# A change to a kernel

A Trainium2 kernel in raw Bass. Each change is traced through the code before it is run; then its result is given, and at the end why.

## The inputs

From the reference program:

~~~python
D_MODEL = 1024
BATCH = 1
SEQ = 512
DEPTH = 1
CTX_LEN = 256
GRID_W = 64
RET_W = D_MODEL // 2
RET_HEADS = 4
RET_HEAD_DIM = RET_W // RET_HEADS
FOURIER_W = D_MODEL - RET_W
FOURIER_GROUPS = 4
FOURIER_GROUP_DIM = FOURIER_W // FOURIER_GROUPS
MIX_W = RET_W + FOURIER_W
IN_W = 4 * RET_W + FOURIER_W
D_FF = ((8 * D_MODEL // 3 + 127) // 128) * 128
CONV_WIDTH = 3
CHUNK = 128
ROPE_BASE = 10000.0
NORM_EPS = 1e-6
N_MOD = 6
CONV_WIDTH_2 = D_MODEL // 2
CONV_KERNEL = 31
N_HEADS = 8
HEAD_DIM = 64
ATT_WIDTH = N_HEADS * HEAD_DIM
N_BRANCH = 2
D_FF_2 = -(-8 * D_MODEL // (3 * 256)) * 256
IN_COLS = 2 * CONV_WIDTH_2 + 3 * ATT_WIDTH + N_BRANCH * D_MODEL
Q_BLOCK = 128
EPS = 1e-6
_drawn_inputs = setup_inputs
def setup_inputs(seed=0):
    out = dict(first_inputs(seed))
    for name, value in second_inputs(seed + 1).items():
        if name != "x":
            out[name + "_2"] = value
    return out
def setup_inputs(seed=0):
    import zlib
    import numpy as np
    out = dict(_drawn_inputs(seed))
    spreads = {}
    factors = {'conv_b': 5.012,
     'pre_mix_g_2': 5.974,
     'post_mix_g_2': 6.766,
     'pre_ffn_g_2': 16.84,
     'post_ffn_g_2': 29.122,
     'conv_b_2': 8.0,
     'conv_ln_g_2': 29.369,
     'conv_ln_b_2': 28.141}
    for name, (base, spread) in spreads.items():
        noise = np.random.default_rng([zlib.crc32(name.encode()), seed]).standard_normal(out[name].shape)
        drawn = base * np.exp(spread * noise) if base else spread * noise
        out[name] = __import__('jax').numpy.asarray(drawn.astype(out[name].dtype))
    for name, factor in factors.items():
        out[name] = (out[name] * factor).astype(out[name].dtype)
    return out
~~~

## The kernel

This version passes the check below. Parts that the changes do not touch are left out, as marked.

~~~python
from contextlib import ExitStack
import numpy as np
import concourse.bass as bass
from concourse import mybir
P = 128
D, L, LC = 1024, 512, 256
KT = D // P
TT, TC = L // P, LC // P
HEADS, HD = 4, 128
RET = HEADS * HD
GROUPS = 4
FF = ((8 * D // 3 + 127) // 128) * 128
FT = FF // P
ROW = 64
NH2, HD2 = 8, 64
CW = 512
CT = CW // P
TAPS = 31
EPS = 1e-6
CH = 2048
NEG = -1e30
C_Q, C_KV, C_F, C_DFT, C_G = 0, 2, 6, 9, (8, 10)
C_OUT = 11
C_UP = 15
C_DOWN = C_UP + FT
C_U = C_DOWN + 12
C_K2, C_V2, C_Q2, C_GATES = C_U + 4, C_U + 6, C_U + 8, C_U + 10
C_MERGE = C_GATES + 8
# ... lines 29 to 35 stand in the diff
STEPS_UP = 24
STEPS_DOWN = STEPS_UP + FT + 12
# ... lines 38 to 51 left out
B_O = B_MERGE + 16
B_UP2 = B_O + KT
# ... lines 54 to 57 left out
GATE_ORDER = (*range(12), "mean", 12, 13, "var", 14, 15)
HALVES = tuple(1 if j in (-1, 5, 10, 16) else 2 for j in range(-1, PAIRS + 1))
# ... lines 60 to 65 stand in the diff
HALF, FOLD = L // 2, L // 2 + 2
DFT_W = 4 * FOLD
DOWN_AT = (0, 8, 14, FT)
MIX_ORDER = (4, 0, 5, 1, 6, 7, 2, 3)
def build(nc, weights, ada, ada_later, x_t, ctx_t, vecs, rope, band, pos, csd, masks, sel, x_rows, gain_row, out):
    F, R = mybir.dt.float32, mybir.dt.float32r
    ALU, ACT = mybir.AluOpType, mybir.ActivationFunctionType
    mult, add, sub = ALU.mult, ALU.add, ALU.subtract
    stack = ExitStack()
    with stack:
        KB = 1024
# ... lines 77 to 82 left out
        def over(name, shape, at, dt=F):
            return nc.alloc_sbuf_tensor_at(name, shape, dt, offset=int(at))
        vec = fix("vec", [P, NV])
        ones = fix("ones", [P, P])
        csil = fix("csil", [P, KT])
        csil2 = fix("csil2", [P, KT])
        rstd = fix("rstd", [P, L])
        scratch = fix("scratch", [P, 2, L])
# ... lines 91 to 101 left out
        ysum, ybias, yscale = fix("ysum", [P, 2 * TT]), fix("ybias", [P, TT]), fix("yscale", [P, TT])
# ... lines 103 to 108 left out
        H0 = base[0]
        hH, hL = fix("hH", [P, KT, L], R), fix("hL", [P, KT, L], R)
        W_AT = base[0]
        raw, WH = fix("raw", [P, SLOTS, CH]), fix("WH", [P, SLOTS, CH], R)
        WL = over("WL", [P, SLOTS, CH], W_AT, R)
        HALF_AT = base[0]
        ada_half = fix("ada_half", [P, 2, ADA_W])
        U = base[0]
# ... lines 117 to 149 left out
        upper = over("upper", [P, 2, HALF], U + 68 * KB)
        middle = over("middle", [P, GROUPS], U + 67 * KB)
# ... lines 152 to 157 stand in the diff
        q2H, q2L = over("q2H", [P, 4, L], U + 16 * KB, R), over("q2L", [P, 4, L], U + 24 * KB, R)
        k2H, k2L = over("k2H", [P, 4, L], U + 32 * KB, R), over("k2L", [P, 4, L], U + 40 * KB, R)
        v2F = over("v2F", [P, TT, CW], U + 48 * KB)
        maskR = over("maskR", [P, 4, P], U + 56 * KB, R)
        gates, gates_k = over("gates", [P, 10, L], U + 58 * KB), over("gates_k", [P, 2, 4, L], U + 32 * KB)
        spH = over("spH", [P, 2, SP_W], U + 78 * KB, R)
        spL = over("spL", [P, 2, SP_W], U + 89 * KB, R)
        mgH, mgL = over("mgH", [P, KT, L], H0 + 16 * KB, R), over("mgL", [P, KT, L], U + 78 * KB, R)
        atF = over("atF", [P, 2, L], HALF_AT)
# ... lines 167 to 173 stand in the diff
        odd_sq, last_xy, sums = [], [], []
        for m, at in enumerate((U + 88 * KB, U + 88 * KB, U + 16 * KB, U + 88 * KB)):
# ... lines 176 to 179 left out
        bank = [stack.enter_context(nc.psum_tensor(f"bank{i}", [P, 512], F)) for i in range(8)]
        sems = {}
        class Sems:
            def __getattr__(self, name):
                if name not in sems:
                    sems[name] = stack.enter_context(nc.semaphore(name))
                return sems[name]
# ... lines 187 to 196 stand in the diff
            return 16 * c + (n + 1 if n < of - 1 else 16)
        def gate_buf(i):
            return gates[:, i, :] if i < 10 else gates_k[:, i % 2, (i - 10) // 2, :]
# ... lines 200 to 213 left out
        block = stack.enter_context(nc.Block())
        class Chain:
# ... lines 216 to 223 left out
            def link(self, ins):
                self.need(self.mark(ins))
        @block.sync
        def _(sp):
            sp.dma_start(vec[:, :], vecs).then_inc(s.vec_in, 16)
            for i in range(4):
                ks = slice(2 * i, 2 * i + 2)
                sp.dma_start(xT[:, ks, :], x_t[:, ks, :]).then_inc(x_in[i], 16)
            for i in range(ADA_FIRST):
                sp.dma_start(adaf[:, i, :], ada[i]).then_inc(adaf_in[i], 16)
                if i in (0, 2):
                    sp.dma_start(raw[:, i // 2, :], weights[i // 2]).then_inc(raw_in[i // 2], 16)
            sp.dma_start(raw[:, 2, :], weights[2]).then_inc(raw_in[2], 16)
            sp.dma_start(ctxT[:, :, :], ctx_t).then_inc(s.ctx_in, 16)
# ... lines 238 to 257 stand in the diff
            pool.dma_start(selT[:, :], sel).then_inc(s.sel_in, 16)
            nc.gpsimd.memset(csil_pair[:, :, :], 0.0).then_inc(s.const_set, 1)
            nc.gpsimd.memset(eps[:, :], EPS).then_inc(s.const_set, 1)
            nc.gpsimd.memset(ones[:, :], 1.0).then_inc(s.const_set, 1)
# ... lines 262 to 281 left out
            for q in range(4):
                pool.dma_start(gain_row.rearrange("(k q j) -> q k j", q=4, j=32)[q], gpT[32 * q:32 * q + KT, :])\
                    .then_inc(s.rows_out, 16)
            pool.wait_ge(s.rows_out, 64)
            pool.dma_start(gpB[:, :], gain_row.partition_broadcast(P)).then_inc(s.rows_in, 16)
            for k in range(KT):
                pool.wait_ge(s.turned, k + 2)
                blocks = xB[:, k % 4, :].rearrange("p (b j) -> p b j", j=32)
                for q in range(4):
                    at = slice(P * k + 32 * q, P * k + 32 * q + 32)
# ... lines 292 to 307 stand in the diff
                    A(hi[:, k, :], tmp[:, k % 4, 0:width], ACT.Identity, bias=shift(k)).then_inc(done_s, 1)
            def inverse_root(to, mean_of, scale, ready):
                own.link(A(to, mean_of, ACT.Ln, bias=eps[:, :], scale=scale))
                A(to, to, ACT.Exp, scale=-0.5).then_inc(ready, 1)
# ... lines 312 to 315 left out
            A(csil[:, :], v("c", 0, KT), ACT.Silu).then_inc(s.csil_ready, 1)
            A(csil_pair[:, :, 0], v("c", 0, KT), ACT.Silu).then_inc(s.pair_ready, 1)
# ... lines 318 to 379 left out
            for d in range(2):
                for h in range(HEADS):
                    A(zeta[:, d, h, :], v("mpos", d * TC, TC), ACT.Exp,
                      scale=lg[:, 0, d * HEADS + h:d * HEADS + h + 1]).then_inc(s.zeta_exp, 1)
# ... lines 384 to 401 left out
            def token_decays(h):
# ... lines 403 to 406 left out
                A(xi[:, 0, :], posT[:, :], ACT.Exp, scale=lg[:, 0, h:h + 1]).then_inc(s.xi_ready, 1)
                A(xi[:, 1, :], posT[:, :], ACT.Exp, scale=lg[:, 1, HEADS + h:HEADS + h + 1],
                  bias=lg[:, 2, HEADS + h:HEADS + h + 1]).then_inc(s.xi_ready, 1)
            def o_square(h):
# ... lines 411 to 420 stand in the diff
                    token_decays(0)
                    states_hi(1)
# ... lines 423 to 540 left out
            for t in range(FT):
# ... lines 542 to 544 left out
                for x, tmp in enumerate((tA, tB)):
                    act.wait_ge(s.mm_done, done(C_UP + t, x, 2))
                    A(tmp[:, j, :], bank[2 * (t % 3) + x][:, :], ACT.Identity, bias=v("cb", x * FT + t),
                      scale=v("cw", 2 * FT + x * FT + t)).then_inc(s.conv_mid, 1)
# ... lines 549 to 552 left out
                act.wait_ge(s.ffn_mul, t + 1)
                A(GH[:, t, :], tB[:, j, :], ACT.Copy).then_inc(s.ffn_hi, 1)
            down_phase(1, C_DOWN)
            next_norm(2, C_U)
            for i in range(4):
                if i in (1, 2):
                    split_hi(C_U + i + 2)
                act.wait_ge(s.mm_done, done(C_U + i, 1, 2))
                if i >= 2:
# ... lines 562 to 569 stand in the diff
                    c, n = c0 + i // 2, i % 2
                    if n == 0:
                        split_hi(c + 1)
# ... lines 573 to 575 left out
                    if c0 == C_K2:
                        A(k2H[:, i, :], bank[i][:, :], ACT.Copy).then_inc(ready, 1)
                    else:
                        A(q2H[:, i, :], bank[i][:, :], ACT.Copy, scale=HD2 ** -0.5).then_inc(ready, 1)
# ... lines 580 to 586 stand in the diff
                    act.wait_ge(s.z_done, 2 * p + e + 1)
                    if p:
                        act.wait_ge(s.sp_sum, 2 * p + e - 1)
                    A(sptmp[:, e, 0:w], bank[2 * (p % 2) + e][:, 0:w], ACT.Abs).then_inc(s.sp_step, 1)
                for e in range(2):
                    act.wait_ge(s.sp_step, 4 * p + e + 1)
                    A(sptmp[:, e, 0:w], sptmp[:, e, 0:w], ACT.Exp, scale=-1.0).then_inc(s.sp_step, 1)
# ... lines 594 to 616 left out
            for j in range(-1, PAIRS):
# ... lines 618 to 633 left out
                if j % 4 in (1, 2):
                    passed_hi(j)
# ... lines 636 to 643 stand in the diff
            act.wait_ge(s.ln_mul, CT)
            for k in range(CT):
                A(cacc[:, k, :], cacc[:, k, :], ACT.Silu, scale=v("lng", k), bias=v("lnb", k)).then_inc(s.c_silu, 1)
            for k in range(CT):
                act.wait_ge(s.c_silu, k + 1)
                A(cH[:, k, :], cacc[:, k, :], ACT.Copy).then_inc(s.c_hi, 1)
# ... lines 650 to 656 stand in the diff
            for p in range(4):
# ... lines 658 to 661 left out
                for n in (2 * p, 2 * p + 1):
                    act.wait_ge(s.mix_sum, GROUPS + n + 1)
                    A(mgH[:, n, :], scratch[:, 0, :], ACT.Copy).then_inc(s.mix_hi, 1)
# ... lines 665 to 667 left out
            for t in range(FT):
                j = t % 2
                if t:
                    split_hi(C_UP2 + t + 2)
# ... lines 672 to 701 stand in the diff
                for q in range(4):
                    at = slice(CH // 4 * q, CH // 4 * (q + 1))
                    TT_(WL[:, slot, at], raw[:, slot, at], WH[:, slot, at], sub)\
                        .then_inc(s.lo_part if q < 3 else s.lo_done, 1)
# ... lines 706 to 874 left out
            def cross(h):
# ... lines 876 to 880 left out
                TT_(scratch[:, 0, :], bank[3][:, :], xi[:, 1, :], mult).then_inc(s.cross_read, 1)
            def cross_sum(h):
                dve.wait_ge(s.cross_read, h + 1)
                own.link(TT_(comb[:, :], comb[:, :], scratch[:, 0, :], add))
            def o_add(h):
# ... lines 886 to 892 stand in the diff
                if i < TT * HEADS:
# ... lines 894 to 914 left out
            def half_sums(i):
                dve.wait_ge(s.f_edge, i + 1)
                b, to = bank[2 + i % 2], fold[:, i % 2, :, :]
# ... lines 918 to 1069 left out
            for t in range(FT):
# ... lines 1071 to 1085 left out
                TT_(tB[:, j, :], tA[:, j, :], tB[:, j, :], mult).then_inc(s.ffn_mul, 1)
                ada_steps(2 if t % 2 or t == 10 else 1)
                dve.wait_ge(s.ffn_hi, t + 1)
                TT_(GL[:, t, :], tB[:, j, :], GH[:, t, :], sub).then_inc(s.ffn_lo, 1)
# ... lines 1090 to 1092 left out
            down_phase(1, C_DOWN, B_DOWN, C_U)
            assert ada_next[0] == STEPS, ada_next
# ... lines 1095 to 1101 stand in the diff
                for _ in range(count):
                    o = conv_n[0]
# ... lines 1104 to 1108 left out
                    if shift == 0:
                        dve.wait_ge(s.bank_free, B_K2)
# ... lines 1111 to 1171 left out
            for j in range(-1, PAIRS):
# ... lines 1173 to 1176 left out
                else:
                    conv_taps(taps - 3)
# ... lines 1179 to 1185 stand in the diff
                if j + 1 < PAIRS:
                    softplus_sum(j + 1)
# ... lines 1188 to 1194 left out
                if j == 11:
                    assert conv_n[0] == TAPS * CT
# ... lines 1197 to 1203 stand in the diff
            head_pair(3)
            for k in range(CT):
                dve.wait_ge(s.c_hi, k + 1)
                TT_(cL[:, k, :], cacc[:, k, :], cH[:, k, :], sub).then_inc(s.c_lo, 1)
            for p in range(4):
                if p < 3:
                    split_lo(C_MERGE + p + 2)
                for x in range(2):
                    n = 2 * p + x
# ... lines 1213 to 1219 stand in the diff
                    TT_(scratch[:, 0, :], scratch[:, 0, :], scratch[:, 1, :], add).then_inc(s.mix_sum, 1)
                    dve.wait_ge(s.mix_hi, KT + n + 1)
                    TT_(mgL[:, n, :], scratch[:, 0, :], mgH[:, n, :], sub).then_inc(s.mix_lo, 1)
            out_phase(2, C_O, B_O, C_UP2)
            dve.wait_ge(s.const_set, 9)
# ... lines 1225 to 1260 stand in the diff
            def mm3(o, lh, ll, rh, rl, start, stop, skip=False):
                mm(o, lh, rh, start=start, stop=False, skip_group_check=skip)
                mm(o, lh, rl, start=False, stop=False, skip_group_check=skip)
                return mm(o, ll, rh, start=False, stop=stop, skip_group_check=skip)
            def have(c):
                pe.wait_ge(s.lo_done, c + 1)
            def wblock(c, k, a, b):
                slot = c % SLOTS
                return WH[:, slot, 256 * k + a:256 * k + b], WL[:, slot, 256 * k + a:256 * k + b]
            def project(o, c, n, src_h, src_l, ks, start=True, stop=True, ready=None):
                for x, (kb, k) in enumerate(ks):
                    if ready is not None:
                        pe.wait_ge(ready[0], ready[1] + x + 1)
                    wh, wl = wblock(c, kb, P * n, P * n + P)
                    ins = mm3(o, wh, wl, src_h[:, k, :], src_l[:, k, :], start and x == 0, stop and x == len(ks) - 1)
                return ins
            def project_pair(c, src_h, src_l, ks, ready, of, to=(0, 1)):
                for x, (kb, k) in enumerate(ks):
                    pe.wait_ge(ready[0], ready[1] + x + 1)
                    for n in range(2):
                        wh, wl = wblock(c, kb, P * n, P * n + P)
# ... lines 1282 to 1360 left out
            for p in range(2):
# ... lines 1362 to 1385 left out
                for tt in range(TC):
                    for k in range(KT):
                        pe.wait_ge(s.hc_lo, k + 1)
                        wh, wl = wblock(c, k, 0, 256)
                        ts = slice(P * tt, P * tt + P)
                        ins = mm3(bank[4 + tt][:, 0:256], hcH[:, k, ts], hcL[:, k, ts], wh, wl, k == 0, k == KT - 1)
                    ins.then_inc(s.mm_done, step(2 + tt, 4))
                slot, c = 1, C_KV + 2 * p + 1
                have(c)
                for b in range(3):
# ... lines 1396 to 1403 left out
                    for half in range(2):
                        hh, hl = (hH, hL) if b < 2 else (hcH, hcL)
                        tt = 2 * b + half if b < 2 else half
                        for k in range(KT):
                            wh, wl = wblock(c, k, 0, 256)
                            ts = slice(P * tt, P * tt + P)
                            ins = mm3(bank[b][:, 256 * half:256 * half + 256], hh[:, k, ts], hl[:, k, ts], wh, wl,
                                      k == 0, k == KT - 1)
                    ins.then_inc(s.mm_done, step(b, 3))
# ... lines 1413 to 1420 stand in the diff
                    h, j = divmod(i, TT)
                    if j == 0:
# ... lines 1423 to 1473 left out
            def tokens(g):
                slot = C_DFT % SLOTS
# ... lines 1476 to 1482 left out
                for part, o in enumerate((even, odd)):
                    for st in range(2):
                        at = slice(HALF * part + P * st, HALF * part + P * st + P)
                        ws = slice(FOLD * (2 * st + part), FOLD * (2 * st + part + 1))
# ... lines 1487 to 1502 left out
            features(1)
            have(C_DFT)
# ... lines 1505 to 1511 stand in the diff
            pe.wait_ge(s.f_sum, GROUPS)
            tokens(1)
# ... lines 1514 to 1642 left out
            for part in range(2):
                c, slot = C_V2 + part, (C_V2 + part) % SLOTS
                have(c)
                for i in range(TT):
                    if part == 0:
                        free(B_V2 + i)
                    for k in range(4):
                        ts, ws = slice(P * i, P * i + P), slice(CW * k, CW * k + CW)
# ... lines 1651 to 1658 left out
            def gate_free(q):
# ... lines 1660 to 1662 left out
                    return
                last = GATE_ORDER[q - 2]
# ... lines 1665 to 1673 stand in the diff
                halves_n[0] += 1
                q = GATE_ORDER.index(i)
# ... lines 1676 to 1681 left out
                if part:
                    ins.then_inc(s.mm_done, step(i % 2, 2))
                    if i in (11, 13):
# ... lines 1685 to 1691 stand in the diff
                if p == 0:
                    pe.wait_ge(s.bank_free, B_Q2 + 2)
                elif p == 1:
                    pe.wait_ge(s.bank_free, B_MERGE)
# ... lines 1696 to 1744 left out
            for p in range(4):
                have(C_MERGE + p)
                for x, y in ((0, 1), (1, 1), (0, 0), (1, 0)) if p == 0 else ((0, 1), (0, 0), (1, 1), (1, 0)):
                    if 2 * p + x >= 2:
                        free(B_MERGE + 4 * p + 2 * x + 1)
                    src = (cH, cL) if y == 0 else (q2H, q2L)
# ... lines 1751 to 1756 left out
            pe.wait_ge(s.bank_free, B_UP2)
            lead(C_UP2, (0, 2), 3 * KT)
            third(C_UP2 + 2, 4, 2)
            for t in range(3, FT):
                have(C_UP2 + t)
# ... lines 1762 to 1792 stand in the diff
def col(i, width=P):
    return slice(i * width, (i + 1) * width)
def weight_stream(w_in, w_out, w_up, w_down, w_in2, w_conv, w_att, w_o, w_ffn_in, w_ffn_out, dft):
    out = np.zeros((N_CHUNKS, P, CH), np.float32)
    def put(c, w, cols, at=0):
# ... lines 1798 to 1806 left out
    for p in range(4):
# ... lines 1808 to 1812 left out
        for j in range(3):
            rows = slice(DOWN_AT[j] * P, DOWN_AT[j + 1] * P)
# ... lines 1815 to 1844 left out
    masks = np.stack([np.eye(P), np.where(key >= query, NEG, 0.0), np.where(key >= query, -1.0, 0.0),
                      -np.ones((P, P))], 1).astype(f32)
# ... lines 1847 to 1857 left out
    rope, band, pos, csd, dft, masks = tables()
# ... lines 1859 to 1882 left out
~~~

## The check

Each version is built for the chip and then run in the instruction-level simulator with its race detector on. The run must end, and the outputs must be finite and agree with the reference within bounds. A version can fail by a data race, a semaphore race, a deadlock, NaN or inf, wrong values, a read of memory that it has not written, or a refusal by the build. The simulator fills memory that was never written with NaN and refuses most reads of bytes that still belong to an earlier tile. The race detector takes semaphore waits and drains, with what follows from them, as order. Queue order serves between TensorE's matmuls and transposes, except in the row-tile case below; on another engine it does not order a compute instruction's write after an earlier compute instruction's read, whatever the distance. It also counts as data races, when nothing orders them, two engines on one PSUM bank and 32-partition quadrant, reads included; two matmuls from different row tiles of one tiling mode into one bank and quadrant; and two Pool instructions in which different Q7 cores both read or both write the same 16 partitions, the cores being counted from each operand's start partition. A wait on an engine's compute instruction covers its earlier compute instructions. Most reads of SBUF or PSUM bytes last written under another tensor's name are refused, padding included.

## Change 1, to the kernel above

~~~diff
--- before.py
+++ after.py
@@ -29,7 +29,9 @@
 C_O = C_MERGE + 4
 C_UP2 = C_O + 4
 C_DOWN2 = C_UP2 + FT
-N_CHUNKS = C_DOWN2 + FT // 2
+PAIRED = FT // 2
+C_REST = C_DOWN2 + PAIRED
+N_CHUNKS, N_LOADS = C_REST, C_REST + PAIRED
 ADA_FIRST = 8
 ADA_W = 1024
 ADA_GROUPS = 10
@@ -60,6 +62,17 @@
 TAPS_AT = (2, 7, 4, 10, 5, 5, 7, 8, 5, 5, 7, 6)
 GATE_HI_AT, GATE_LO_AT = (-1, 1, 4, 6, 8, 10, 12, 14), (0, 2, 5, 7, 9, 11, 13, 15)
 SLOTS = 3
+RING4 = C_DOWN2 + 2
+def slot_of(c):
+    return c % SLOTS if c < RING4 else (0, 3, 1, 2)[(c - RING4) % 4]
+def loads_up_to(c):
+    return sum(slot_of(x) == slot_of(c) for x in range(c + 1))
+assert [slot_of(RING4 - x) for x in (3, 2, 1)] == [0, 1, 2]
+PAIR_W = HALF_L = 256
+T_SUM, T_LOW, T_DIFF, T_HIGH, T_LAST, T_ROW1, T_ROW2 = range(7)
+W_A11, W_A21, W_A12, W_A22 = range(4)
+GATE_COPIES = 16
+BIAS_AT, GAIN_AT = (1, 2, 4, 6), (7, 8, 3, 5)
 Y_BANKS = {0: (2, 3, 0, 1), 1: (2, 3, 0, 1), 2: (0, 1, 2, 3), 3: (2, 3, 0, 1)}
 U_BANKS = (0, 2, 4, 2)
 BAND = L + (TT - 1) * P
@@ -152,6 +165,13 @@
         mixH, mixL = over("mixH", [P, KT, L], U + 32 * KB, R), over("mixL", [P, KT, L], U + 48 * KB, R)
         GH, GL = over("GH", [P, FT, L], U, R), over("GL", [P, FT, L], U + 44 * KB, R)
         tmp1 = over("tmp1", [P, 4, L], U)
+        gH = over("gH", [P, PAIRED, 4, PAIR_W], U + 56 * KB, R)
+        pair_at = [U + 7 * KB * q for q in range(8)] + [HALF_AT] + [H0 - 16 * KB + 7 * KB * q for q in range(2)]
+        gF = [over(f"gF{q}", [P, 7, PAIR_W], at) for q, at in enumerate(pair_at)]
+        gL = [over(f"gL{q}", [P, 7, PAIR_W], at, R) for q, at in enumerate(pair_at)]
+        parts, gained = over("parts", [P, TT, 7 * PAIR_W], U), over("gained", [P, TT, 7 * PAIR_W], U + 28 * KB)
+        raw3, WH3 = over("raw3", [P, CH], H0 + 16 * KB), over("WH3", [P, CH], H0 + 24 * KB, R)
+        WL3 = over("WL3", [P, CH], H0 + 16 * KB, R)
         tA, tB = over("tA", [P, 2, L], U + 88 * KB), over("tB", [P, 2, L], U + 92 * KB)
         yT = over("yT", [P, KT, L], H0)
         uT, cacc = over("uT", [P, CT, L], U), over("cacc", [P, CT, L], U + 8 * KB)
@@ -167,7 +187,7 @@
         sptmp = scratch
         spF = (over("spF0", [P, 2, L], ACC_AT), over("spF1", [P, 2, L], HALF_AT + 4 * KB))
         xB, gpB = over("xB", [P, 4, L], HALF_AT), over("gpB", [P, D], ACC_AT)
-        x_tok, y_tok = over("x_tok", [P, TT, D], H0), over("y_tok", [P, TT, D], H0 + 16 * KB)
+        x_tok = over("x_tok", [P, TT, D], H0)
         mask_in = over("mask_in", [P, 4, P], U + 16 * KB)
         lnsq = over("lnsq", [P, CT, L], U)
         cH, cL = over("cH", [P, CT, L], U, R), over("cL", [P, CT, L], U + 8 * KB, R)
@@ -187,10 +207,22 @@
         s = Sems()
         x_in = [stack.enter_context(nc.semaphore(f"x{i}_in")) for i in range(4)]
         adaf_in = [stack.enter_context(nc.semaphore(f"adaf{i}_in")) for i in range(ADA_FIRST)]
-        raw_in = [stack.enter_context(nc.semaphore(f"raw{i}_in")) for i in range(SLOTS)]
+        raw_in = [stack.enter_context(nc.semaphore(f"raw{i}_in")) for i in range(SLOTS + 1)]
         ada_in = [stack.enter_context(nc.semaphore(f"ada_half{i}_in")) for i in range(2)]
         def v(name, i, n=1):
             return vec[:, VAT[name] + i:VAT[name] + i + n]
+        def raw_of(c, a=0, b=CH):
+            return raw[:, slot_of(c), a:b] if slot_of(c) < SLOTS else raw3[:, a:b]
+        def hi_of(c, a=0, b=CH):
+            return WH[:, slot_of(c), a:b] if slot_of(c) < SLOTS else WH3[:, a:b]
+        def lo_of(c, a=0, b=CH):
+            return WL[:, slot_of(c), a:b] if slot_of(c) < SLOTS else WL3[:, a:b]
+        def quarters(c, first, last, by=1):
+            return raw_of(c).rearrange("p (b j) -> p b j", j=CW)[:, first:last:by, :]
+        def split_width(c):
+            return 3 * CW if c >= C_REST else CH
+        def piece(of, t, half):
+            return of[:, t, CW * half:CW * half + CW]
         def step(n, of):
             return 1 if n < of - 1 else 17 - of
         def done(c, n, of):
@@ -238,20 +270,19 @@
             sp.dma_start(ropeT[:, :, :], rope).then_inc(s.tables_in, 16)
             sp.dma_start(csd_in[:, :], csd).then_inc(s.tables_in, 16)
             def load_chunk(c):
-                if c >= SLOTS:
-                    sp.wait_ge(s.mm_done, 16 * (c - SLOTS + 1))
-                sp.dma_start(raw[:, c % SLOTS, :], weights[c]).then_inc(raw_in[c % SLOTS], 16)
+                sp.wait_ge(s.mm_done, 16 * (c - (SLOTS if c <= RING4 else SLOTS + 1) + 1))
+                sp.dma_start(raw_of(c), weights[c if c < C_REST else c - PAIRED]).then_inc(raw_in[slot_of(c)], 16)
             sp.dma_start(bandT[:, :], band).then_inc(s.places_in, 16)
             sp.dma_start(posT[:, :], pos).then_inc(s.places_in, 16)
             for c in range(3, C_U + 5):
                 load_chunk(c)
-            sp.dma_start(mask_in[:, :, :], masks).then_inc(s.mask_in, 16)
-            for c in range(C_U + 5, N_CHUNKS):
+            sp.dma_start(mask_in[:, :, :], masks).then_inc(s.tables_in, 16)
+            for c in range(C_U + 5, N_LOADS):
                 load_chunk(c)
             for i in range(2 * TT):
                 sp.wait_ge(s.x_new, 3 * KT + i + 1)
-                at = slice(CW * (i % 2), CW * (i % 2) + CW)
-                sp.dma_start(out[P * (i // 2):P * (i // 2) + P, at], x_tok[:, i // 2, at]).then_inc(s.out_done, 16)
+                t, at = (2, 3, 0, 1)[i // 2], slice(CW * (i % 2), CW * (i % 2) + CW)
+                sp.dma_start(out[P * t:P * t + P, at], x_tok[:, t, at]).then_inc(s.out_done, 16)
             sp.wait_ge(s.out_done, 16 * 2 * TT)
         @block.gpsimd
         def _(pool):
@@ -292,16 +323,23 @@
                     pool.dma_start(x_rows[:, at].rearrange("(b i) j -> i b j", i=32), blocks[32 * q:32 * q + 32, :, :])\
                         .then_inc(s.rows_out, 16)
                 pool.wait_ge(s.rows_out, 64 * (k + 2))
-            pool.wait_ge(s.mm_done, 16 * C_DOWN2)
+            pool.wait_ge(s.mm_done, 16 * (C_DOWN2 + 4))
             pool.dma_start(x_tok[:, :, :], x_rows.rearrange("(t p) c -> p t c", p=P)).then_inc(s.rows_in, 16)
+            pool.wait_ge(s.rows_in, 32)
+            for t in range(TT):
+                pool.wait_ge(s.row_ready, t + 1)
+                nc.gpsimd.tensor_tensor(piece(gained, t, 1), piece(parts, t, 1), gpB[:, CW:D], mult)\
+                    .then_inc(s.gain_row1, 1)
         @block.scalar
         def _(act):
             A = nc.scalar.activation
             own = Chain(act, s.act_own)
             def split_hi(c, width=CH):
-                slot = c % SLOTS
-                act.wait_ge(raw_in[slot], 16 * (c // SLOTS) + 16)
-                A(WH[:, slot, 0:width], raw[:, slot, 0:width], ACT.Copy).then_inc(s.hi_done, 1)
+                if c >= C_DOWN2:
+                    act.wait_ge(s.w_sum, 2 * (c - C_DOWN2) + 2)
+                else:
+                    act.wait_ge(raw_in[slot_of(c)], 16 * loads_up_to(c))
+                A(hi_of(c, 0, width), raw_of(c, 0, width), ACT.Copy).then_inc(s.hi_done, 1)
             def norm_hi(m, tmp, hi, width, mul_s, done_s, shift):
                 for k in range(KT):
                     act.wait_ge(mul_s, m * KT + k + 1)
@@ -411,10 +449,10 @@
                 act.wait_ge(s.o_sum, h + 1)
                 A(scratch[:, 1, :], oT[:, h, :], ACT.Square).then_inc(s.osq_ready, 1)
             def o_root(h):
-                act.wait_ge(s.ostat_done, h + 1)
+                act.wait_ge(s.head_stat, h + 1)
                 if h:
                     act.wait_ge(s.o_norm, h)
-                inverse_root(rstd[:, :], bank[1][:, :], 1.0 / HD, s.oroot_ready)
+                inverse_root(rstd[:, :], bank[1][:, :], 1.0 / HD, s.head_root)
             for i in range(TT * HEADS):
                 h, j = divmod(i, TT)
                 if i == 0:
@@ -562,8 +600,8 @@
                     act.wait_ge(s.bank_free, B_U + 2 * (i - 1))
                 else:
                     act.wait_ge(s.h_lo, 3 * KT)
-                A(scratch[:, i % 2, :], bank[U_BANKS[i] + 1][:, :], ACT.Sigmoid).then_inc(s.u_sig, 1)
-            act.wait_ge(s.mask_in, 16)
+                A(scratch[:, i % 2, :], bank[U_BANKS[i] + 1][:, :], ACT.Sigmoid).then_inc(s.gate_sig, 1)
+            act.wait_ge(s.tables_in, 48)
             A(maskR[:, :, :], mask_in[:, :, :], ACT.Copy).then_inc(s.mask_ready, 1)
             for c0, ready in ((C_K2, s.k2_hi), (C_V2, None), (C_Q2, s.q2_hi)):
                 for i in range(4):
@@ -580,7 +618,7 @@
             pin_ln_exp()
             def gate_copy(i):
                 act.wait_ge(s.mm_done, gate_done(i))
-                A(gate_buf(i), bank[6 + GATE_ORDER.index(i) % 2][:, :], ACT.Copy).then_inc(s.gate_out, 1)
+                A(gate_buf(i), bank[6 + GATE_ORDER.index(i) % 2][:, :], ACT.Copy).then_inc(s.copied, 1)
             def softplus(p):
                 w = P * (p % 4 + 1)
                 for e in range(2):
@@ -636,8 +674,8 @@
                 if j + 1 < PAIRS:
                     softplus_hi(j + 1)
                 if j == 14:
-                    act.wait_ge(s.lnstat_done, 2)
-                    inverse_root(rstd[:, :], bank[7][:, :], 1.0 / CW, s.lnroot_ready)
+                    act.wait_ge(s.head_stat, HEADS + 2)
+                    inverse_root(rstd[:, :], bank[7][:, :], 1.0 / CW, s.head_root)
                 if j in GATE_HI_AT:
                     split_hi(C_GATES + GATE_HI_AT.index(j) + 1)
             act.preload_act_table(ACT.Silu)
@@ -650,7 +688,7 @@
             gate_copy(15)
             def gate_sigmoids(n):
                 for i in (n, 8 + n):
-                    act.wait_ge(s.gate_out, i + 1)
+                    act.wait_ge(s.copied, i + 1)
                     A(gate_buf(i), gate_buf(i), ACT.Sigmoid).then_inc(s.gate_sig, 1)
             act.preload_act_table(ACT.Sigmoid)
             gate_sigmoids(0)
@@ -672,30 +710,63 @@
                 act.wait_ge(s.mm_done, done(C_UP2 + t, 0, 2))
                 if t >= 2:
                     act.wait_ge(s.bank_free, B_UP2 + 2 * t - 2)
-                A(tA[:, j, :], bank[2 * (t % 3)][:, :], ACT.Silu).then_inc(s.ffn_silu, 1)
-                act.wait_ge(s.bank_free, B_UP2 + 2 * t + 2)
-                A(GH[:, t, :], tB[:, j, :], ACT.Copy).then_inc(s.ffn_hi, 1)
+                A(scratch[:, j, :], bank[2 * (t % 3)][:, :], ACT.Silu).then_inc(s.ffn_silu, 1)
+                if j:
+                    act.wait_ge(s.ffn_mul, FT + 3 * (t // 2) + 3)
+                    A(gH[:, t // 2, :, :], gF[t // 2][:, 0:4, :], ACT.Copy).then_inc(s.ffn_hi, 1)
             pin_ln_exp()
-            for q in range(FT // 2 - 2):
-                split_hi(C_DOWN2 + q + 2)
-            for i in range(2 * TT):
-                t, half = divmod(i, 2)
-                act.wait_ge(s.y_done, i + 1)
-                A(scratch[:, half, :], bank[i][:, :], ACT.Square, accum_out=ysum[:, i:i + 1]).then_inc(s.yy_ready, 1)
-                if half:
-                    act.wait_ge(s.yy_ready, 3 * KT + i + 1)
-                    act.wait_ge(s.y_scaled, 3 * KT + 3 * t + 1)
-                    own.link(A(yscale[:, t:t + 1], ysum[:, i:i + 1], ACT.Ln, bias=ybias[:, t:t + 1], scale=1.0 / D))
-                    A(yscale[:, t:t + 1], yscale[:, t:t + 1], ACT.Exp, scale=-0.5).then_inc(s.root_ready, 1)
+            def rest_hi(q):
+                act.wait_ge(s.mm_done, 16 * (C_DOWN2 + q) + 16)
+                A(gH[:, q, 0:3, :], gF[q][:, 4:7, :], ACT.Copy).then_inc(s.ffn_hi, 1)
+            def keep(n, banks, t, half):
+                act.wait_ge(s.y_done, n)
+                for x in range(2):
+                    A(piece(parts, t + x, half), bank[banks + x][:, :], ACT.Copy).then_inc(s.copied, 1)
+            for i in range(2 * PAIRED - 2):
+                if i == PAIRED + 1:
+                    keep(1, 6, 2, 1)
+                    keep(2, 2, 0, 0)
+                    keep(3, 4, 0, 1)
+                split_hi(C_DOWN2 + i + 2, split_width(C_DOWN2 + i + 2))
+                if 2 <= i < PAIRED + 2:
+                    rest_hi(i - 2)
+            def row_square(n, t, half, src):
+                if n >= 2:
+                    act.wait_ge(s.yy_ready, 3 * KT + n - 1)
+                A(scratch[:, n % 2, :], src, ACT.Square, accum_out=ysum[:, 2 * t + half:2 * t + half + 1])                    .then_inc(s.yy_ready, 1)
+            for t in range(TT):
+                act.wait_ge(s.row_ready, t + 1)
+                row_square(t, t, 1, piece(parts, t, 1))
+            for n, t in enumerate((2, 3, 0, 1)):
+                if t >= 2:
+                    act.wait_ge(s.y_done, 3 + t + 1)
+                    row_square(TT + n, t, 0, bank[t][:, :])
+                else:
+                    act.wait_ge(s.row_ready, 5 + t)
+                    row_square(TT + n, t, 0, piece(parts, t, 0))
+                act.wait_ge(s.yy_ready, 3 * KT + 5 + n)
+                act.wait_ge(s.y_scaled, 3 * KT + BIAS_AT[t])
+                own.link(A(yscale[:, t:t + 1], ysum[:, 2 * t:2 * t + 1], ACT.Ln, bias=ybias[:, t:t + 1], scale=1.0 / D))
+                A(yscale[:, t:t + 1], yscale[:, t:t + 1], ACT.Exp, scale=-0.5).then_inc(s.root_ready, 1)
         @block.vector
         def _(dve):
             V = nc.vector
             TT_, TS, STT = V.tensor_tensor, V.tensor_scalar, V.scalar_tensor_tensor
             own = Chain(dve, s.dve_own)
             def split_lo(c, width=CH):
-                slot = c % SLOTS
                 dve.wait_ge(s.hi_done, c + 1)
-                TT_(WL[:, slot, 0:width], raw[:, slot, 0:width], WH[:, slot, 0:width], sub).then_inc(s.lo_done, 1)
+                TT_(lo_of(c, 0, width), raw_of(c, 0, width), hi_of(c, 0, width), sub).then_inc(s.lo_done, 1)
+            def weight_sums(c):
+                dve.wait_ge(raw_in[slot_of(c)], 16 * loads_up_to(c))
+                a11, a21 = raw_of(c, CW * W_A11, CW * W_A11 + CW), raw_of(c, CW * W_A21, CW * W_A21 + CW)
+                a12, a22 = raw_of(c, CW * W_A12, CW * W_A12 + CW), raw_of(c, CW * W_A22, CW * W_A22 + CW)
+                if c < C_REST:
+                    TT_(a21, a21, a22, add).then_inc(s.w_sum, 1)
+                    TT_(a12, a11, a22, sub).then_inc(s.w_sum, 1)
+                else:
+                    TT_(a21, a21, a11, add).then_inc(s.w_sum, 1)
+                    dve.wait_ge(s.w_sum, 2 * (c - C_DOWN2) + 1)
+                    TT_(quarters(c, 0, 3, 2), quarters(c, 0, 3, 2), quarters(c, 2, 4), add).then_inc(s.w_sum, 1)
             def split_lo_parts(c, lead):
                 slot = c % SLOTS
                 dve.wait_ge(s.hi_done, c + 1)
@@ -886,7 +957,7 @@
                 dve.wait_ge(s.pv_done, TT * h + TT)
                 TT_(oT[:, h, :], bank[6 if h % 2 == 0 else 0][:, :], comb[:, :], add).then_inc(s.o_sum, 1)
             def o_scale(h):
-                dve.wait_ge(s.oroot_ready, h + 1)
+                dve.wait_ge(s.head_root, h + 1)
                 TT_(oT[:, h, :], oT[:, h, :], rstd[:, :], mult).then_inc(s.o_norm, 1)
             for i in range(TT * HEADS + 1):
                 h, j = divmod(i, TT)
@@ -1095,7 +1166,7 @@
             for i in range(4):
                 if i in (1, 2):
                     split_lo(C_U + i + 2)
-                dve.wait_ge(s.u_sig, i + 1)
+                dve.wait_ge(s.gate_sig, i + 1)
                 TT_(uT[:, i, :], bank[U_BANKS[i]][:, :], scratch[:, i % 2, :], mult).then_inc(s.bank_free, 2)
             conv_n = [0]
             def conv_taps(count):
@@ -1179,7 +1250,7 @@
                 if j == 14:
                     channel_sum(lnsq)
                 if j == 15:
-                    dve.wait_ge(s.lnroot_ready, 1)
+                    dve.wait_ge(s.head_root, HEADS + 1)
                     for k in range(CT):
                         TT_(cacc[:, k, :], cacc[:, k, :], rstd[:, :], mult).then_inc(s.ln_mul, 1)
                     split_lo(C_MERGE + 1)
@@ -1197,7 +1268,7 @@
                     dve.wait_ge(s.conv_tap, TAPS * CT)
                     channel_sum(cacc)
                 if j == 12:
-                    dve.wait_ge(s.lnstat_done, 1)
+                    dve.wait_ge(s.head_stat, HEADS + 1)
                     own.link(TS(rstd[:, :], bank[6][:, :], 1.0 / CW, None, mult))
                     for k in range(CT):
                         TT_(cacc[:, k, :], cacc[:, k, :], rstd[:, :], sub).then_inc(s.ln_center, 1)
@@ -1213,7 +1284,7 @@
                     dve.wait_ge(s.mm_done, done(C_MERGE + p, x, 2))
                     if n:
                         dve.wait_ge(s.mix_lo, KT + n)
-                    dve.wait_ge(s.gate_sig, 2 * n + 2)
+                    dve.wait_ge(s.gate_sig, 4 + 2 * n + 2)
                     TT_(scratch[:, 0, :], gate_buf(n), bank[2 * x][:, :], mult)
                     TT_(scratch[:, 1, :], gate_buf(8 + n), bank[2 * x + 1][:, :], mult).then_inc(s.bank_free, 2)
                     dve.wait_ge(s.bank_free, B_MERGE + 2 * (n + 1))
@@ -1225,36 +1296,96 @@
             own.link(TT_(gp3[:, 0:KT], mod[:, GATE_AT[3]:GATE_AT[3] + KT], v("p3", 0, KT), mult))
             V.transpose(gpT[:, :], gp3[:, :]).then_inc(s.turned, 1)
             dve.wait_ge(s.x_new, 3 * KT)
+            def pair_lo(q):
+                dve.wait_ge(s.ffn_hi, FT + q + 1)
+                TT_(gL[q][:, 0:4, :], gF[q][:, 0:4, :], gH[:, q, :, :], sub).then_inc(s.ffn_lo, 1)
             for t in range(FT):
                 j = t % 2
+                if t >= FT - 2:
+                    weight_sums(C_UP2 + t + 2)
                 if t:
                     split_lo(C_UP2 + t + 2)
                 if 1 <= t <= KT:
                     if t > 4:
                         dve.wait_ge(s.rows_out, 64 * (t - 3))
                     V.transpose(xB[:, (t - 1) % 4, :], xT[:, t - 1, :]).then_inc(s.turned, 1)
+                q = t // 2
+                if t == 2 * 8:
+                    dve.wait_ge(s.rows_out, 64 * (KT + 1))
                 dve.wait_ge(s.ffn_silu, FT + t + 1)
                 dve.wait_ge(s.mm_done, done(C_UP2 + t, 1, 2))
-                TT_(tB[:, j, :], tA[:, j, :], bank[2 * (t % 3) + 1][:, :], mult).then_inc(s.bank_free, 2)
-                dve.wait_ge(s.ffn_hi, FT + t + 1)
-                TT_(GL[:, t, :], tB[:, j, :], GH[:, t, :], sub).then_inc(s.ffn_lo, 1)
-            for q in range(FT // 2 - 2):
-                split_lo(C_DOWN2 + q + 2)
+                TT_(gF[q][:, 1 + j:4 + j:2, :], scratch[:, j, :].rearrange("p (h c) -> p h c", h=2),
+                    bank[2 * (t % 3) + 1][:, :].rearrange("p (h c) -> p h c", h=2), mult).then_inc(s.bank_free, 2)
+                if j:
+                    dve.wait_ge(s.bank_free, B_UP2 + 2 * t + 2)
+                    TT_(gF[q][:, T_ROW1:T_ROW2 + 1, :], gF[q][:, T_LOW:T_DIFF + 1, :], gF[q][:, T_HIGH:T_LAST + 1, :],
+                        add).then_inc(s.ffn_mul, 1)
+                    TT_(gF[q][:, T_SUM, :], gF[q][:, T_LOW, :], gF[q][:, T_LAST, :], add).then_inc(s.ffn_mul, 1)
+                    dve.wait_ge(s.ffn_mul, FT + 3 * q + 2)
+                    TT_(gF[q][:, T_DIFF:T_HIGH + 1, :], gF[q][:, T_DIFF:T_HIGH + 1, :], gF[q][:, T_LOW:T_LAST + 1:3, :],
+                        sub).then_inc(s.ffn_mul, 1)
+                elif t:
+                    pair_lo(q - 1)
+            pair_lo(PAIRED - 1)
+            def rest_lo(q):
+                dve.wait_ge(s.ffn_hi, FT + PAIRED + q + 1)
+                TT_(gL[q][:, 4:7, :], gF[q][:, 4:7, :], gH[:, q, 0:3, :], sub).then_inc(s.ffn_lo, 1)
+            both, upper_rows = slice(0, 2), slice(2, 4)
+            first_half, second_half = slice(0, CW), slice(CW, D)
+            def combine(n):
+                if n == 0:
+                    dve.wait_ge(s.copied, GATE_COPIES + 6)
+                    own.link(TT_(parts[:, upper_rows, second_half], parts[:, upper_rows, second_half],
+                                 parts[:, both, second_half], add))
+                elif n == 1:
+                    own.link(TT_(parts[:, upper_rows, second_half], parts[:, upper_rows, second_half],
+                                 parts[:, both, first_half], add))
+                elif n == 2:
+                    dve.wait_ge(s.mm_done, 16 * C_REST)
+                    for x in range(2):
+                        TT_(piece(parts, x, 1), piece(parts, x, 1), bank[x][:, :], add).then_inc(s.row_ready, 1)
+                elif n == 3:
+                    for x in range(2):
+                        own.link(TT_(piece(parts, x, 0), bank[x][:, :], piece(parts, x, 0), sub))
+            for i in range(2 * PAIRED - 2):
+                c = C_DOWN2 + i + 2
+                weight_sums(c)
+                if 2 <= i < PAIRED + 2:
+                    rest_lo(i - 2)
+                if PAIRED + 2 <= i:
+                    combine(i - PAIRED - 2)
+                split_lo(c, split_width(c))
+            def row_bias(t, n):
+                dve.wait_ge(s.yy_ready, 3 * KT + n)
+                TS(ybias[:, t:t + 1], ysum[:, 2 * t + 1:2 * t + 2], 1.0 / D, EPS, mult, add).then_inc(s.y_scaled, 1)
+            def last_add(t, n):
+                dve.wait_ge(s.gain_row1, t + 1)
+                dve.wait_ge(s.root_ready, 3 + n + 1)
+                for half in range(2):
+                    if half == 0:
+                        dve.wait_ge(s.y_scaled, 3 * KT + GAIN_AT[t])
+                    STT(piece(x_tok, t, half), piece(gained, t, half), yscale[:, t:t + 1], piece(x_tok, t, half),
+                        mult, add).then_inc(s.x_new, 1)
             dve.wait_ge(s.rows_in, 32)
-            for i in range(2 * TT):
-                t, half = divmod(i, 2)
-                at = slice(CW * half, CW * half + CW)
-                dve.wait_ge(s.yy_ready, 3 * KT + i + 1)
-                if half == 0:
-                    TS(ybias[:, t:t + 1], ysum[:, i:i + 1], 1.0 / D, EPS, mult, add).then_inc(s.y_scaled, 1)
-                TT_(y_tok[:, t, at], bank[i][:, :], gpB[:, at], mult).then_inc(s.y_scaled, 1)
-                if half:
-                    dve.wait_ge(s.y_scaled, 3 * KT + 3 * t + 3)
-                    dve.wait_ge(s.root_ready, 3 + t + 1)
-                    for x in range(2):
-                        at = slice(CW * x, CW * x + CW)
-                        STT(x_tok[:, t, at], y_tok[:, t, at], yscale[:, t:t + 1], x_tok[:, t, at], mult, add)\
-                            .then_inc(s.x_new, 1)
+            row_bias(0, 1)
+            row_bias(1, 2)
+            for x in range(2):
+                dve.wait_ge(s.y_done, 3 + x + 1)
+                TT_(piece(parts, 2 + x, 1), bank[4 + x][:, :], piece(parts, 2 + x, 1), sub).then_inc(s.row_ready, 1)
+            for x in range(2):
+                dve.wait_ge(s.y_done, 3 + 3 + x)
+                TT_(piece(gained, 2 + x, 0), bank[2 + x][:, :], gpB[:, first_half], mult).then_inc(s.y_scaled, 1)
+                own.link(TT_(piece(parts, x, 0), bank[2 + x][:, :], piece(parts, x, 0), add))
+                row_bias(2 + x, 3 + x)
+            last_add(2, 0)
+            for x in range(2):
+                dve.wait_ge(s.y_done, 3 + 5 + x)
+                TT_(piece(parts, x, 0), bank[6 + x][:, :], piece(parts, x, 0), sub).then_inc(s.row_ready, 1)
+                dve.wait_ge(s.row_ready, 5 + x)
+                TT_(piece(gained, x, 0), piece(parts, x, 0), gpB[:, first_half], mult).then_inc(s.y_scaled, 1)
+                if x == 0:
+                    last_add(3, 1)
+                last_add(x, 2 + x)
         @block.tensor
         def _(pe):
             mm = nc.tensor.matmul
@@ -1413,8 +1544,8 @@
             def o_stat(h):
                 pe.wait_ge(s.osq_ready, h + 1)
                 if h:
-                    pe.wait_ge(s.oroot_ready, h)
-                mm(bank[1][:, :], ones[:, :], scratch[:, 1, :], start=True, stop=True).then_inc(s.ostat_done, 1)
+                    pe.wait_ge(s.head_root, h)
+                mm(bank[1][:, :], ones[:, :], scratch[:, 1, :], start=True, stop=True).then_inc(s.head_stat, 1)
             pe.wait_ge(s.kc_lo, 4)
             for i in range(TT * HEADS + 2):
                 if i < TT * HEADS:
@@ -1505,7 +1636,7 @@
             pe.wait_ge(s.o_sum, HEADS)
             pe.wait_ge(s.mod_read, 1)
             tokens(0)
-            pe.wait_ge(s.oroot_ready, HEADS)
+            pe.wait_ge(s.head_root, HEADS)
             g_tile(0)
             features(2)
             features(3)
@@ -1665,9 +1796,9 @@
                 if last == "mean":
                     pe.wait_ge(s.ln_center, 1)
                 elif last == "var":
-                    pe.wait_ge(s.lnroot_ready, 1)
+                    pe.wait_ge(s.head_root, HEADS + 1)
                 else:
-                    pe.wait_ge(s.gate_out, last + 1)
+                    pe.wait_ge(s.copied, last + 1)
             halves_n = [0]
             def gate_half():
                 i, part = divmod(halves_n[0], 2)
@@ -1685,7 +1816,7 @@
                         gate_free(q + 1)
                         pe.wait_ge(s.ln_part, 3 if i == 11 else 6)
                         mm(bank[6 + (q + 1) % 2][:, :], ones[:, :], lnsq[:, 0, :], start=True, stop=True)\
-                            .then_inc(s.lnstat_done, 1)
+                            .then_inc(s.head_stat, 1)
             def scores(p):
                 a, x = divmod(p, 4)
                 j, w = 3 - x, P * (x + 1)
@@ -1762,31 +1893,57 @@
                 for x in range(2):
                     pe.wait_ge(s.bank_free, B_UP2 + 2 * (t - 3) + x + 1)
                     project(bank[2 * (t % 3) + x][:, :], C_UP2 + t, x, hH, hL, ALL).then_inc(s.mm_done, step(x, 2))
-            def rows(q, t, half, first, last):
-                at = slice(P * t, P * t + P)
-                o = bank[2 * t + half][:, :]
-                for kk in range(2):
-                    k, ws = 2 * q + kk, slice(D * kk + CW * half, D * kk + CW * half + CW)
-                    slot = (C_DOWN2 + q) % SLOTS
-                    wh, wl = WH[:, slot, ws], WL[:, slot, ws]
-                    ins = mm3(o, GH[:, k, at], GL[:, k, at], wh, wl, first and kk == 0, last and kk == 1)
+            def product(c, q, at, lows, block, to, rows=(0, 1), start=False, stop=False):
+                wh, wl = hi_of(c, CW * block, CW * block + CW), lo_of(c, CW * block, CW * block + CW)
+                for x in rows:
+                    ts = slice(P * x, P * x + P)
+                    ins = mm3(bank[to + x][:, :], gH[:, q, at, ts], gL[q][:, lows + at, ts], wh, wl, start, stop, True)
                 return ins
-            Q = FT // 2
-            for q in range(Q - 2):
-                have(C_DOWN2 + q)
-                pe.wait_ge(s.ffn_lo, FT + 2 * q + 2)
-                for t in (3, 1, 2, 0):
-                    if q == 0 and t < 3:
-                        pe.wait_ge(s.bank_free, B_UP2 + 2 * (FT, FT - 2, FT - 1)[t])
-                    for half in range(2):
-                        ins = rows(q, t, half, q == 0, False)
+            for q in range(PAIRED):
+                c, first, last = C_DOWN2 + q, q == 0, q == PAIRED - 1
+                have(c)
+                pe.wait_ge(s.ffn_lo, FT + q + 1)
+                for at, block, to, freed in ((T_SUM, W_A12, 6, 0), (T_HIGH, W_A11, 2, FT - 2), (T_LOW, W_A21, 4, FT - 1),
+                                             (T_DIFF, W_A22, 0, FT)):
+                    if first and freed:
+                        pe.wait_ge(s.bank_free, B_UP2 + 2 * freed)
+                    ins = product(c, q, at, 0, block, to, (0, 1), first, last)
+                    if last and to:
+                        ins.then_inc(s.y_done, 1)
                 ins.then_inc(s.mm_done, 16)
-            have(C_DOWN2 + Q - 1)
-            pe.wait_ge(s.ffn_lo, 2 * FT)
-            for t in range(TT):
-                for half in range(2):
-                    rows(Q - 2, t, half, False, False)
-                    rows(Q - 1, t, half, False, True).then_inc(s.y_done, 1)
+            def row1(q, start=False, stop=False):
+                return product(C_REST + q, q, 1, 4, W_A21, 4, (0, 1), start, stop)
+            def last_column(q, stop=False):
+                return product(C_REST + q, q, 0, 4, W_A11, 2, (0, 1), False, stop)
+            def row2(q, rows=(0, 1), stop=False):
+                return product(C_REST + q, q, 2, 4, W_A12, 6, rows, False, stop)
+            for q in range(PAIRED - 3):
+                have(C_REST + q)
+                pe.wait_ge(s.ffn_lo, FT + PAIRED + q + 1)
+                if q == 0:
+                    pe.wait_ge(s.copied, GATE_COPIES + 4)
+                last_column(q)
+                row2(q)
+                if q == 0:
+                    pe.wait_ge(s.copied, GATE_COPIES + 6)
+                row1(q, q == 0).then_inc(s.mm_done, 16)
+            e, f, g = range(PAIRED - 3, PAIRED)
+            have(C_REST + e)
+            pe.wait_ge(s.ffn_lo, FT + 2 * PAIRED)
+            row1(e)
+            have(C_REST + f)
+            row1(f)
+            last_column(e)
+            last_column(f)
+            row2(e)
+            have(C_REST + g)
+            for x in range(2):
+                product(C_REST + g, g, 1, 4, W_A21, 4, (x,), False, True).then_inc(s.y_done, 1)
+            for x in range(2):
+                product(C_REST + g, g, 0, 4, W_A11, 2, (x,), False, True).then_inc(s.y_done, 1)
+            for x in range(2):
+                row2(f, (x,))
+                row2(g, (x,), True).then_inc(s.y_done, 1)
 def tiles(w, cols):
     k = w.shape[0] // P
     return np.concatenate([w[:, c].reshape(k, P, -1) for c in cols], axis=2).transpose(1, 0, 2)
~~~

### Trace

1. Hunks in order.
- Constants: FT=22, PAIRED=11, C_DOWN=37, C_U=49, C_GATES=59, C_MERGE=67, C_O=71, C_UP2=75, C_DOWN2=97, C_REST=108, N_LOADS=119.
- `RING4`=99; `slot_of` cycles 0,3,1,2 from chunk 99.
- New overlays gH, gF, gL, parts, gained, raw3, WL3, WH3; y_tok removed.
- A fourth `raw_in`; slot helpers.
- SP: ring wait, `mask_in` counted on `tables_in`, output order 2,3,0,1.
- Pool: later x_tok load, four products on `gain_row1`.
- `split_hi` waits on `w_sum` from chunk 97.
- Merged semaphores `head_stat`, `head_root`, `gate_sig`, `copied` (many hunks, ACT, DVE, PE).
- ACT, DVE, PE: last FFN rewritten as a seven-product down projection over banks 0 to 7.

2. Merged counts. `head_stat` and `head_root` take four increments first, so `HEADS+1` and `HEADS+2` name the old 1 and 2. `gate_sig` is offset by 4, and `copied` reaches 16 before `keep`. `tables_in` reaches 48 with rope, csd and masks. Could the masks increment meet an earlier wait for 32? The masks DMA follows `load_chunk(53)`, which waits for `mm_done` 16·51, far past the table users; those waits are left out.

3. Ring. Chunk 99 (slot 0) waits 16·97, the end of chunk 96, also slot 0. Chunk 100 (slot 3) waits 16·97: raw3 and WH3 lie at H0+16..32 KB, over hL, whose last readers are chunk 96's matmuls. Chunk 101 (slot 1) waits 16·98 for chunk 97, and 118 waits 16·115 for chunk 114. PE gives `mm_done` 16 for chunks 97..107 and 108..115, topping at 16·116, so every wait is reachable. `loads_up_to(100)`=1 matches `raw_in[3]`.

4. Layout. gF0..7 fill U..U+56 KB; gH is 11×4 KB, ending at U+100 KB, where spL (89+11) appears to end too. gF8 is 7 KB in the 8 KB at HALF_AT, over xB, guarded at t=16 by `rows_out` 64·9, the last store's count. gF9 and gF10 cover H0−16..H0−2 KB; the tensor there is declared in lines left out. The earliest write is at t=18, after all xT transposes on DVE.

5. Up loop. ACT's Silu into `scratch[:, j]` waits `bank_free` B_UP2+2t−2, the DVE product of t−2. Trips t=0 and 1 have no such wait; earlier scratch readers are left out, with the `mm_done` wait standing behind the norm. DVE writes gF rows 1,3 (j=0) and 2,4 (j=1). The sums wait B_UP2+2t+2; the in-place difference of rows 2,3 waits `ffn_mul` FT+3q+2, covering both sums. ACT waits FT+3q+3; `pair_lo` waits `ffn_hi` FT+q+1. gL rows 0:4 overwrite gF after ACT's read. Closed by those waits.

6. `weight_sums`, c<108. The first op writes a21 and reads a22; the second writes a12 from a11, a22: disjoint. For c≥108 the second writes quarters 0,2 from 2,3 after `w_sum` 2(c−97)+1. Output quarter 2 is also the second input's first block: element order reads quarter 2 before overwriting it, and the Trainium skill, page "VectorE: DVE Perf Modes", gives `tensor_tensor` no two-port mode. `split_lo` waits `hi_done`, which follows `w_sum`.

7. Rest split and cycles. `rest_hi(q)` waits 16(97+q)+16, product q done, before rewriting gH[q,0:3]. ACT does `split_hi(99+i)` then `rest_hi(i−2)`: at i=2, chunk 101 already needed chunk 97. `keep` at i=12 needs `y_done` 1..3 from chunk 107, whose split was at i=8 and whose `ffn_lo` need is 33, from `pair_lo`. PE rest q=0 needs chunk 108 (i=9), `ffn_lo` 34 (i=2) and `copied` 20 (i=12). ACT's i=11 splits chunk 110, whose load needs chunk 106 only. DVE's i=12 `rest_lo(10)` needs ACT's i=12, after `keep`, needing chunk 107 only. No cycle appears.

8. Does `parts` overwrite live gL? parts is 4×7 KB at U, so parts[t] covers gF[t]. `piece(.,t,half)` covers columns 0..1023, rows 0:4, dead after the first products. Rows 4:7 stay untouched. gained covers gF4..7 rows 0:4 likewise. `keep(1)` waits `y_done` 1, a matmul after chunks 97..106. Reads come under the name parts after writes under it: keep writes (2,1),(3,1),(0,0),(1,0),(0,1),(1,1); pieces (2,0),(3,0) are never read.

9. `combine`, i=13..19. n=0 waits `copied` 22, reads parts[0:2, second half] and links. n=1 links. n=2 overwrites pieces (0,1),(1,1), read by n=0: the link waited on that. n=3 overwrites (x,0), read by n=1, linked too. Banks 0,1 are read after `mm_done` 16·108, and PE does not write them again.

10. Bank reuse by PE. Rest q=0 waits `copied` 20 before banks 2,3 and 6,7, and 22 before banks 4,5: matches keep's order 6,2,4. Banks 2,3,6,7 continue with start=False after a stop, with `skip_group_check` True. The Trainium skill, page "PSUM — Partial Sum Buffer", states that the last flag leaves the written-bits set, so accumulation continues. First-use waits: banks 2,3 (t=19) at 2·20, banks 4,5 (t=20) at 2·21, banks 0,1 (t=21) at 2·22. Banks 6,7 have none; chunk 97's `ffn_lo` wait follows all earlier DVE work.

11. Tail banks. `y_done` 4,5 are banks 4,5; 6,7 are banks 2,3; 8,9 are banks 6,7. ACT: `for n, t in enumerate((2, 3, 0, 1))`, t=2: `act.wait_ge(s.y_done, 3 + t + 1)` = 6, then `row_square(TT + n, t, 0, bank[t][:, :])` reads bank 2. DVE, x=0: `dve.wait_ge(s.y_done, 3 + 3 + x)` = 6, then two reads of `bank[2 + x]`. Is one ordered after the other?

12. DVE's waits before those reads: `yy_ready` 25 and 26 (`row_bias(0,1)`, `(1,2)`), `y_done` 4,5,6. ACT's bank-2 square is increment 24+5=29, so DVE does not wait for it. The removed code had `dve.wait_ge(s.yy_ready, 3 * KT + i + 1)` before reading `bank[i]`; that wait went with the block. ACT's waits before its read: `row_ready` up to 4, given by DVE's bank 4,5 subtractions, which precede the bank-2 reads; `yy_ready` 27, its own; `y_done` 6. The `y_scaled` wait on BIAS_AT[2]=4 comes after the square. PE's `y_done` depends on neither read. Both engines read all of bank 2 with no order either way. The page cited in step 10 counts a ScalarE read against a VectorE read of one bank and quadrant as a collision, and the check does too. Bank 3 repeats it: ACT has seen `y_scaled` 4, after the x=0 reads only, while DVE has seen `yy_ready` 27.

13. Remaining places. `y_scaled` order: bias0, bias1, gain2, bias2, gain3, bias3, gain0, gain1, giving 1,2,4,6 and 7,8,3,5 as tabled. `row_ready` 5,6 come from the bank 6,7 subtractions. Pool reads SBUF only, on equal partitions, after `rows_in` 32 and `row_ready`. x_tok at H0..+16 KB avoids raw3; `last_add` follows `rows_in` 32.

14. Weighing. Ring, overlays and counts close on printed waits; some earlier guards are left out. The unordered ACT and DVE reads of bank 2 hold on every schedule. The forecast is a data race there, as a PSUM bank conflict, unless the build refuses something first.

Verdict before the run: it fails with a data race (chance of passing: 6 in 100).

### Result

The version failed with a data race.

~~~text
PsumBankConflict: PSUM bank conflict (core 0): Activation READ(bank2) and the earlier DVE READ(bank2) both use PSUM bank 2, partitions 0-31, and nothing orders them: the earlier instruction is DVE instruction #1206 and engine Activation is only synchronized with DVE instructions through #1204.
Prior Instruction I-4963 : DVE TensorTensor out=[dt.float32@parts_156_set:[[7168, 128], [1, 512]]] in=[dt.float32@bank2_set:[[512, 128], [1, 512]], dt.float32@parts_156_set:[[7168, 128], [1, 512]]] op=AluOpType.add  update:S[dve_own]++1
Current Instruction I-2354 : ACT Activation wait:S[yy_ready]>=27 out=[dt.float32@scratch_54_set:[[1024, 128], [1, 512]], dt.float32@ysum_67_set+4:[[8, 128], [1, 1]]] in=[dt.float32@bank2_set:[[512, 128], [1, 512]], 0, 1, 0] func=ActivationFunctionType.Square  update:S[yy_ready]++1
~~~

## Trying a fix

Step 12 found this: I-2354, ACT's square of bank 2 waiting on `yy_ready` 27, and I-4963, DVE #1206, its add from bank 2, are unordered; ACT knows DVE only through #1204. DVE must wait for `yy_ready` 29 and 30 before reading banks 2 and 3.

~~~diff
--- before.py
+++ after.py
@@ -1375,4 +1375,5 @@
             for x in range(2):
                 dve.wait_ge(s.y_done, 3 + 3 + x)
+                dve.wait_ge(s.yy_ready, 3 * KT + 5 + x)
                 TT_(piece(gained, 2 + x, 0), bank[2 + x][:, :], gpB[:, first_half], mult).then_inc(s.y_scaled, 1)
                 own.link(TT_(piece(parts, x, 0), bank[2 + x][:, :], piece(parts, x, 0), add))
~~~

The new waits put both DVE reads of each bank after ACT's square. No cycle appears: square 29 needs only `row_ready` 4, given before the wait. Square 30 follows ACT's root for t=2, which needs `y_scaled` 28, given by `row_bias(2, 3)` in the x=0 pass. The last subtractions read banks 6 and 7, which ACT no longer reads. The remaining risk is a later fault hidden by this stop, or wrong values; the seven products recombine correctly on paper. Chance of passing: 85 in 100.

The patched version passed the check.

The run confirms that ordering the two readers of banks 2 and 3 ends the message and that the outputs agree; the patched version was not run on a chip. The patch cures the fault and gives up only the unordered reads. "DVE must wait" is too strong, since ACT could wait for DVE's reads instead. "needs only `row_ready` 4" is false: that square also waits for `y_done` 6 and `yy_ready` 27.

## Why change 1 failed

Two engines on one PSUM bank and quadrant must be ordered, reads included, even when both have waited for the matmul that filled it. That is the check's rule, and the Trainium skill, page "PSUM — Partial Sum Buffer", has it too. Before the change, `dve.wait_ge(s.yy_ready, 3 * KT + i + 1)` stood before DVE's read of `bank[i]`. A chip is exposed too: that page reports a collision error and wrong read data when such reads overlap.

The trace in hindsight. Steps 11 and 12 decided it, naming the bank, both readers and the dropped wait. The bank 3 conflict they also named is closed in the patched version by the same line at x=1; its failure was not run.

Step 10 is false in "chunk 97's `ffn_lo` wait follows all earlier DVE work": that wait is for 23, `pair_lo(0)` at t=2; `have(97)` reaches further, to `split_lo(97)` at t=20.

Steps 2, 4 and 5 rested on left-out lines (table users, the tensor under gF9 and gF10, earlier scratch readers), and step 4 guessed the end of spL. The patched version leaves those unchanged, which settles them and the build doubt for the check, not for the chip.

To carry over. When a rewrite lets two engines access one PSUM bank and quadrant, reads included, check that waits order one access after the other, directly or through another engine. List the waits of the removed block that did this before.
